# A change to a kernel

A Trainium2 kernel in raw Bass. Each change is traced through the code before it is run; then its result is given, and at the end why.

## The inputs

From the reference program:

~~~python
D_MODEL = 1024
BATCH = 1
SEQ = 512
DEPTH = 2
CHUNK = 64
N_A = max(1, DEPTH // 2)
N_B = DEPTH - N_A
GDN_HEADS = 8
GDN_HEAD_DIM = 128
GDN_WIDTH = GDN_HEADS * GDN_HEAD_DIM
CONV_WIDTH = 4
SB_HEADS = 16
SB_HEAD_DIM = 64
SB_WIDTH = SB_HEADS * SB_HEAD_DIM
Q_BLOCK = 128
EPS = 1e-6
DEPTH_2 = 1
HEAD_DIM = 64
MIX_WIDTH = D_MODEL
FOURIER_WIDTH = MIX_WIDTH // 2
ATTN_WIDTH = MIX_WIDTH - FOURIER_WIDTH
N_FOURIER_GROUPS = FOURIER_WIDTH // HEAD_DIM
N_SLOTS = ATTN_WIDTH // HEAD_DIM
DILATED_CONFIGS = ((128, 1), (512, 4), (2048, 16))
N_CFG = len(DILATED_CONFIGS)
N_ATTN_HEADS = N_SLOTS * N_CFG
QKV_WIDTH = N_ATTN_HEADS * HEAD_DIM
IN_WIDTH = 2 * FOURIER_WIDTH + 3 * QKV_WIDTH + ATTN_WIDTH
SPLIT_POINTS = tuple(int(p) for p in np.cumsum([FOURIER_WIDTH, FOURIER_WIDTH, QKV_WIDTH, QKV_WIDTH, QKV_WIDTH]))
NORM_EPS = 1e-6
MASK_VALUE = -1e30
_drawn_inputs = setup_inputs
def setup_inputs(seed=0):
    out = dict(first_inputs(seed))
    for name, value in second_inputs(seed + 1).items():
        if name != "x":
            out[name + "_2"] = value
    return out
def setup_inputs(seed=0):
    import zlib
    import numpy as np
    out = dict(_drawn_inputs(seed))
    spreads = {}
    factors = {'norm_g': 7.386,
     'b_ada': 2.792,
     'o_gain_a': 8.0,
     'kv_norm_g': 8.0,
     'b_ada_kv': 8.0,
     'k_gain': 8.0,
     'q_gain_b': 8.0,
     'norm_w_2': 6.51,
     'q_norm_w_2': 8.0,
     'k_norm_w_2': 8.0}
    for name, (base, spread) in spreads.items():
        noise = np.random.default_rng([zlib.crc32(name.encode()), seed]).standard_normal(out[name].shape)
        drawn = base * np.exp(spread * noise) if base else spread * noise
        out[name] = __import__('jax').numpy.asarray(drawn.astype(out[name].dtype))
    for name, factor in factors.items():
        out[name] = (out[name] * factor).astype(out[name].dtype)
    return out
~~~

## The kernel

This version passes the check below. Parts that the changes do not touch are left out, as marked.

~~~python
from contextlib import ExitStack
import numpy as np
import concourse.bass as bass
from concourse import mybir
F32 = mybir.dt.float32
F32R = mybir.dt.float32r
BF16 = mybir.dt.bfloat16
I32 = mybir.dt.int32
ALU = mybir.AluOpType
ACT = mybir.ActivationFunctionType
LN_EXP = "natural_log_exp_and_others"
T, D = 512, 1024
KD = D // 128
NT = T // 128
HG, CH = 8, 64
HB = 16
HS, NCLS = 8, 4
EPS = 1e-6
BIG = 1e30
LEVELS = [2, 4, 8, 16, 32]
_C = {}
_at = 0
for _name, _n in (("ident", 128), ("ones", 128), ("onesbd", 128), ("tri", 128), ("half0", 128), ("half1", 128),
                  ("decmask", 128), ("m1t", 128), ("lev", 64 * len(LEVELS)), ("negtri", 128), ("negones", 128), ("strict", 128),
                  ("band", 128), ("eps", 1), ("first32", 1)):
    _C[_name] = (_at, _at + _n)
    _at += _n
N_CST = _at
def constants():
# ... lines 30 to 33 left out
    def put(name, v):
        cst[:, _C[name][0]:_C[name][1]] = v
# ... lines 36 to 38 left out
    put("tri", same & (p <= c))
    put("half0", np.broadcast_to(p < CH, (128, 128)))
    put("half1", np.broadcast_to(p >= CH, (128, 128)))
    put("decmask", np.where(same & (p <= c), 0.0, -BIG))
    put("m1t", (p // 2 == c // 2) & (p < c))
# ... lines 44 to 51 left out
    put("eps", EPS)
    put("first32", p % 32 == 0)
    def dft(n):
        angle = 2 * np.pi * (np.outer(np.arange(n), np.arange(n)) % n) / n
        return np.cos(angle) / np.sqrt(n), np.sin(angle) / np.sqrt(n)
    cs, ss = dft(T)
    dft_t = np.stack([cs, ss], 1).astype(np.float32)
# ... lines 59 to 70 left out
    bias = np.stack([np.where(d[:, None, :] >= 0, -slopes[None, :, None] * d[:, None, :], -BIG)
                     for d in (dist_a, dist_b)])
    return {"cst": cst, "dft_t": dft_t, "dft_d": dft_d, "pick": pick.reshape(8, 512),
            "bias": bias.astype(np.float32)}
def mixer_stack(nc, x, c, norm_g, w_ada, b_ada, w_in_a, conv_w_a, a_log_a, dt_bias_a, o_gain_a, w_out_a,
                kv_norm_g, w_ada_kv, b_ada_kv, w_kv, k_gain, w_in_b, q_gain_b, w_out_b, norm_w_2, w_in_2,
                q_norm_w_2, k_norm_w_2, w_fourier_2, w_out_2, cst, dft_t, dft_d, pick, bias, out):
    ctx = ExitStack()
    with ctx:
        def sb(name, shape, dt=F32, scope=None):
            return (scope or ctx).enter_context(nc.sbuf_tensor(name, shape, dt))
        def sem(name):
            return ctx.enter_context(nc.semaphore(name))
        xT = sb("xT", [128, KD, T])
        raw = sb("raw", [128, 2, 2048])
        cs = sb("cs", [128, N_CST])
        cols1 = sb("cols1", [128, 104])
        cols2 = sb("cols2", [128, 122])
        mods = sb("mods", [128, 64])
        amul = sb("amul", [128, 3, KD])
        cact = sb("cact", [128, KD])
        arow = sb("arow", [128, 256])
        qcol = sb("qcol", [128, 16])
        gt = sb("gt", [128, 16, 32])
        bandbf = sb("bandbf", [128, 2, 128], BF16)
        nmx = sb("nmx", [128, 2, 4, HS])
        sme = sb("sme", [128, 2, 4, HS])
        def C(name):
            return cs[:, _C[name][0]:_C[name][1]]
        ident, ones, onesbd, tri = C("ident"), C("ones"), C("onesbd"), C("tri")
        epsc = C("eps")
        with ExitStack() as scope:
            whi = sb("whi", [128, 2, 2048], F32R, scope)
            wlo = sb("wlo", [128, 2, 2048], F32R, scope)
            with ExitStack() as s2:
                work4 = sb("work4", [128, 4, 512], F32, s2)
                tmpu = sb("tmpu", [128, 2, 512], F32, s2)
                rbuf = sb("rbuf", [128, 2, 512], F32, s2)
            with ExitStack() as s2:
                att = sb("att", [128, 3, 1280], F32, s2)
            with ExitStack() as s2:
                sc2 = sb("sc2", [128, 2, 512], F32, s2)
                p2 = sb("p2", [128, 2, 512], F32, s2)
# ... lines 114 to 128 left out
        hold = sb("hold", [128, 12288])
        assert hold is not None
        with ExitStack() as A:
            with ExitStack() as s2:
# ... lines 133 to 136 left out
            with ExitStack() as s2:
                XT = sb("XT", [128, HG, NT, 128], F32, s2)
# ... lines 139 to 155 left out
            V = sb("V", [128, NT, HG, 128], F32, A)
# ... lines 157 to 184 left out
                gf = sb("gf", [128, 4, T], F32, s2)
                pf = sb("pf", [128, NT, 2, 512], F32, s2)
                dfts = sb("dfts", [128, NT, 2, 512], F32, s2)
                wfs = sb("wfs", [64, 8, 64], F32, s2)
                dds = sb("dds", [64, 2, 128], F32, s2)
                wbd = sb("wbd", [128, 4, 2, 128], F32, s2)
            qB = sb("qB", [128, 8, T], F32, Cc)
            with ExitStack() as s2:
                st8 = sb("st8", [8, 8, T], F32, s2)
            kB = sb("kB", [128, 8, T], F32, Cc)
            with ExitStack() as s2:
                kA = sb("kA", [128, 4, T], F32, s2)
                vA = sb("vA", [128, 5, 512], F32, s2)
            with ExitStack() as s2:
                vB = sb("vB", [128, NCLS, 2, 512], F32, s2)
                picks = sb("picks", [8, 4, 128], F32, s2)
            pad_c = sb("pad_c", [128, 18 * 256], F32, Cc)
            biast = sb("biast", [128, 2, 2, 256], F32, Cc)
            vst = sb("vst", [128, 2, 512], F32, Cc)
        ps = ctx.enter_context(nc.psum_tensor("ps", [128, 8, 512], F32))
        dense = [ps[:, b, :] for b in range(4)]
        modps, modrow = ps[:, 7, 0:64], ps[:, 7, 128:384]
        baps = ps[:, 6, :]
        w2q, w2k, w2v = 1024, 2560, 4096
        blocks = ([(w_in_a[0], 512 * i, "ch") for i in range(6)] + [(w_in_a[0], 3072 + 512 * i, "t") for i in range(2)]
                  + [(w_out_a[0], 512 * i, "ch") for i in range(2)]
                  + [(w_kv, 512 * i, "ch") for i in range(2)] + [(w_kv, 1024 + 512 * i, "t") for i in range(2)]
                  + [(w_in_b[0], 512 * i, "ch") for i in range(4)] + [(w_out_b[0], 512 * i, "ch") for i in range(2)]
                  + [(w_in_2, 0, "ch"), (w_in_2, 512, "ch"), (w_in_2, 5632, "ch"),
                     (w_in_2, w2q, "ch"), (w_in_2, w2k, "ch"), (w_in_2, w2v, "t"),
                     (w_in_2, w2q + 512, "ch"), (w_in_2, w2q + 1024, "ch"),
                     (w_in_2, w2k + 512, "ch"), (w_in_2, w2k + 1024, "ch"),
                     (w_in_2, w2v + 512, "t"), (w_in_2, w2v + 1024, "t")]
                  + [(w_out_2, 512 * i, "t") for i in range(2)])
        (D_QKV, D_Z, D_OUTA, D_KB, D_VB, D_QB, D_ZB, D_OUTB, D_U, D_GF, D_GA, D_QA2, D_KA2, D_VA2, D_QB2, D_KB2, D_VB2,
         D_OUT2) = (0, 6, 8, 10, 12, 14, 16, 18, 20, 21, 22, 23, 24, 25, 26, 28, 30, 32)
        ada = ([(w_ada[0], 512 * i) for i in range(6)] + [(w_ada[1], 512 * i) for i in range(6)]
               + [(w_ada_kv, 512 * i) for i in range(4)])
        EARLY = 4
        order = ([("dense", d) for d in range(D_OUTA)]
                 + [("ada", a) for a in range(EARLY, 16)] + [("dense", d) for d in range(D_OUTA, len(blocks))])
        load_of = {what: r for r, what in enumerate(order)}
        def raw_ch(s):
            return raw[:, s, :].rearrange("p (k n) -> p k n", k=KD)
        def early(u):
            return (ada_a if u < 4 else ada_b)[:, u % 4, :].rearrange("p (k n) -> p k n", k=KD)
        halves = [sum(kind == "t" for _, _, kind in blocks[:d]) for d in range(len(blocks))]
        def unit_used(eng, d, s):
            if blocks[d][2] == "ch":
                eng.wait_ge(dense_full, 4 * d + 2 * s + 2)
            elif s == 0:
                eng.wait_ge(half_done, halves[d] + 1)
            else:
                eng.wait_ge(dense_full, 4 * d + 4)
        def unit(buf, s, kind):
            return buf[:, s, :].rearrange("p (k n) -> p k n", k=KD if kind == "ch" else KD // 2)
        SQ_A, SQ_GDN, SQ_B, SQ_KB, SQ_QB, SQ_C, SQ_QA2, SQ_KA2, SQ_QB2, SQ_KB2 = 0, 8, 24, 32, 40, 48, 56, 60, 64, 72
        G_A, G_GDN, G_B, G_KB, G_QB, G_C, G_QA2, G_KA2, G_QB2, G_KB2 = 0, 1, 17, 18, 26, 34, 35, 39, 43, 51
        def ssbank(g):
            return ps[:, 4 + g % 2, :]
        (cst_loaded, rows_loaded, x_loaded, small_loaded, cols_full, cols_ready, cact_ready, xt_full, xt_ready,
         ada_done, mods_ready, sq_ready, sq_used, ss_read, r_ready, u_ready, hhi_ready, hlo_ready, wba_split,
         ba_full) = (sem(n) for n in (
             "cst_loaded", "rows_loaded", "x_loaded", "small_loaded", "cols_full", "cols_ready", "cact_ready",
             "xt_full", "xt_ready", "ada_done", "mods_ready", "sq_ready", "sq_used", "ss_read", "r_ready", "u_ready",
             "hhi_ready", "hlo_ready", "wba_split", "ba_full"))
        ada_loaded = [sem(f"ada_loaded{u}") for u in range(2 * EARLY)]
        raw_loaded = [sem(f"raw_loaded{s}") for s in range(2)]
        hi_ready, lo_ready, half_done, dense_full = (sem(n) for n in ("hi_ready", "lo_ready", "half_done", "dense_full"))
# ... lines 254 to 271 left out
        (fc_loaded, wf_full, wbd_done, pf_full, pf_done, f_full, yf_done, va_zero, sco_full,
         sco_done, exp_done, pt_full, pt_done, wv_full, n_done, st_full, st_done, mixw_act, mixw_dve, pk_full, mixp_done,
         mixhi_done, mixlo_done, out2_done, stored) = (sem(n) for n in (
             "fc_loaded", "wf_full", "wbd_done", "pf_full", "pf_done", "f_full", "yf_done", "va_zero", "sco_full", "sco_done", "exp_done", "pt_full", "pt_done", "wv_full", "n_done", "st_full",
             "st_done", "mixw_act", "mixw_dve", "pk_full", "mixp_done", "mixhi_done", "mixlo_done", "out2_done", "stored"))
        bf_ready, mixt_done, row_done, mod_full = (sem(n) for n in ("bf_ready", "mixt_done", "row_done", "mod_full"))
        bat_done = sem("bat_done")
        v_moved = [sem(f"v_moved{s}") for s in range(2)]
# ... lines 280 to 283 left out
        def even(ap, b):
            return ap.rearrange("p i (n two b) -> p i n two b", two=2, b=b)[:, :, :, 0, :]
        def odd(ap, b):
            return ap.rearrange("p i (n two b) -> p i n two b", two=2, b=b)[:, :, :, 1, :]
        @block.sync
        def _(sp):
            def raw_free(r, s):
                what, n = order[r - 1]
                sp.wait_ge(ada_done if what == "ada" else lo_ready, 2 * n + s + 1)
            def load(r):
                what, n = order[r]
                for s in range(2):
                    if r:
                        raw_free(r, s)
                    if what == "dense" and blocks[n][2] == "t":
                        w, col, _ = blocks[n]
                        src = w[512 * s:512 * s + 512, col:col + 512].rearrange("(k p) n -> p k n", p=128)
                        dst = unit(raw, s, "t")
                    else:
                        w, col = ada[n] if what == "ada" else blocks[n][:2]
                        src = w[:, col + 256 * s:col + 256 * s + 256].rearrange("(k p) n -> p k n", p=128)
                        dst = raw_ch(s)
                    sp.dma_start(dst, src).then_inc(raw_loaded[s], 16)
            sp.dma_start(xnat[:, :, :], x[0].rearrange("(i p) n -> p i n", p=128)).then_inc(x_loaded, 16)
            for u in range(2 * EARLY):
                sp.dma_start(early(u), w_ada[0][:, 256 * u:256 * u + 256].rearrange("(k p) n -> p k n", p=128)
                             ).then_inc(ada_loaded[u], 16)
            load(0)
            with sp.Fori(1, 6) as i:
                for s in range(2):
                    sp.wait_ge(lo_ready, i * 2 + (s - 1))
                    src = w_in_a[0][:, bass.ds(i * 512 + 256 * s, 256)].rearrange("(k p) n -> p k n", p=128)
                    sp.dma_start(raw_ch(s), src).then_inc(raw_loaded[s], 16)
            for r in range(load_of["dense", 6], len(order)):
                load(r)
            for b in range(2):
                for t in range(NT):
                    sp.wait_ge(out2_done, 4 * b + t + 1)
                    sp.dma_start(out[0, 128 * t:128 * t + 128, 512 * b:512 * b + 512],
                                 qB[:, 4 * b + t, :]).then_inc(stored, 16)
            sp.wait_ge(stored, 16 * 2 * NT)
        @block.gpsimd
        def _(pool):
            def split_lo(d, s):
                pool.wait_ge(hi_ready, 2 * d + s + 1)
                pool.tensor_tensor(wlo[:, s, :], raw[:, s, :], whi[:, s, :].bitcast(F32),
                                   ALU.subtract).then_inc(lo_ready, 1)
# ... lines 331 to 337 left out
            for d in (D_Z, D_Z + 1):
                for s in range(2):
                    split_lo(d, s)
            identb = ident.unsqueeze(1).broadcast_to([128, 4, 128])
            def restore(p, lv, s):
                pool.tensor_copy(yib[:, s, lv % 2, :, :], identb).then_inc(yi_init, 1)
# ... lines 344 to 362 left out
            for t in range(NT):
                z = zs[:, t, :].rearrange("p (h n) -> p h n", h=HG)
                pool.tensor_tensor(z, z, ogain[:, :].unsqueeze(1).broadcast_to([128, HG, 128]),
                                   ALU.mult).then_inc(gz_done, 1)
            pool.wait_ge(gate_act, 9)
            for j in range(1, 2 * NT - 1):
                for g in range(2):
                    hs = slice(4 * g, 4 * g + 4)
                    pool.wait_ge(s_done, 2 * (j - 1) + g + 1)
                    decay = gt[:, 12 + j % 2, 8 * (j // 2) + 4 * g:8 * (j // 2) + 4 * g + 4]
                    pool.tensor_tensor(Sgl[:, hs, :], Sst[:, hs, :], decay.unsqueeze(2).broadcast_to([128, 4, 128]),
                                       ALU.mult).then_inc(sg_done, 1)
            for d in range(D_OUTA, D_OUTB):
# ... lines 376 to 387 left out
        def _(act):
            A = nc.scalar.activation
            def rowdma(dst, src):
                act.dma_start(dst, src).then_inc(rows_loaded, 16)
            def as_rows(v, k):
                return v.rearrange("(r p) -> r p", r=k)
            act.dma_start(cs[:, :], cst).then_inc(cst_loaded, 16)
            rowdma(rows[0:8, 0, :], as_rows(c[0], 8))
# ... lines 396 to 411 left out
            def split_hi(d, s):
                act.wait_ge(raw_loaded[s], 16 * (load_of["dense", d] + 1))
                if d:
                    unit_used(act, d - 1, s)
                A(whi[:, s, :], raw[:, s, :], ACT.Copy).then_inc(hi_ready, 1)
            def square(n, src):
                if n >= 4:
                    act.wait_ge(sq_used, n - 3)
                A(work4[:, n % 4, :], src, ACT.Square).then_inc(sq_ready, 1)
# ... lines 421 to 433 left out
            def root(g, summed, width):
                act.wait_ge(sq_used, summed)
                if g >= 2:
                    r_used(g - 2)
                A(rbuf[:, g % 2, :], ssbank(g), ACT.Ln, scale=1.0 / width, bias=epsc).then_inc(ss_read, 1)
                act.wait_ge(ss_read, g + 1)
                A(rbuf[:, g % 2, :], rbuf[:, g % 2, :], ACT.Exp, scale=-0.5).then_inc(r_ready, 1)
            def norm_hi(n, dst, shift):
                act.wait_ge(u_ready, n + 1)
                if shift is None:
                    A(dst, tmpu[:, n % 2, :], ACT.Copy).then_inc(hhi_ready, 1)
                else:
                    A(dst, tmpu[:, n % 2, :], ACT.Identity, bias=shift).then_inc(hhi_ready, 1)
            act.wait_ge(cols_ready, 1)
            A(cact[:, :], cols1[:, 0:8], ACT.Silu).then_inc(cact_ready, 1)
            nc.scalar.preload_act_table_set(LN_EXP)
            for k in range(KD):
# ... lines 451 to 462 left out
            def qkv_block(i):
                for s in range(2):
                    act.wait_ge(raw_loaded[s], (i + (load_of["dense", 0] + 2)) * 16)
                    act.wait_ge(dense_full, i * 4 + (2 * s + 2))
                    A(whi[:, s, :], raw[:, s, :], ACT.Copy).then_inc(hi_ready, 1)
                    for j in (2 * s, 2 * s + 1):
                        act.wait_ge(conv_done, i * 4 + (j + 1))
                        A(qkvT[:, bass.ds(i * 4 + j, 1), :].rearrange("p a n -> p (a n)"), work4[:, j, :],
                          ACT.Silu).then_inc(silu_done, 1)
# ... lines 472 to 475 left out
            def qk_norms(t0):
                for t in range(t0, t0 + 4):
                    square(SQ_GDN + t, qkvT[:, t, :])
                for t in range(t0, t0 + 4):
                    root(G_GDN + t, SQ_GDN + t + 1, 1)
            def z_silu(b):
                for t in range(NT):
                    act.wait_ge(dense_full, 4 * (D_Z + b) + t + 1)
                    A(zs[:, t, 512 * b:512 * b + 512], dense[t], ACT.Silu).then_inc(zs_done, 1)
# ... lines 485 to 556 left out
            def y_hi(i):
                for g in range(2):
                    n = 2 * i + g
                    act.wait_ge(y_tp, n + 1)
                    A(yA_hi[:, 4 * g:4 * g + 4, 128 * i:128 * i + 128],
                      ps[:, 6 + g, :].rearrange("p (h n) -> p h n", h=4), ACT.Copy).then_inc(yhi_done, 1)
# ... lines 563 to 571 left out
            def next_hi(d, s):
                if d + 1 < len(blocks):
                    split_hi(d + 1, s)
            def out_squares(d, base, n):
                for s in range(2):
                    next_hi(d, s)
                    for j in (2 * s, 2 * s + 1):
                        act.wait_ge(res_done, n + j + 1)
                        square(base + (n + j) % 8, xT[:, (n + j) % 8, :])
# ... lines 581 to 588 left out
            def row_squares(d, sq, src, n):
                for s in range(2):
                    next_hi(d, s)
                    for j in (2 * s, 2 * s + 1):
                        act.wait_ge(kq_done, n + j + 1)
                        square(sq + j, src(j))
            def roots(g, sq):
                for j in range(4):
                    root(g + j, sq + j + 1, 64)
            def copies(d, dst, done, func):
                for s in range(2):
                    next_hi(d, s)
                for j in range(4):
                    act.wait_ge(dense_full, 4 * d + j + 1)
                    A(dst(j), dense[j], func).then_inc(done, 1)
# ... lines 604 to 636 left out
            def head_logs(n):
                a = att[:, n % 3, :]
                act.wait_ge(qk_full, n + 1)
                if n >= 3:
                    act.wait_ge(pv_full, n - 2)
                A(a, logits(n % 2), ACT.Abs).then_inc(abs_done, 1)
                act.wait_ge(abs_done, n + 1)
                A(a, a, ACT.Exp, scale=-1.0).then_inc(e_done, 1)
                act.wait_ge(e_done, n + 1)
                A(a, a, ACT.Ln, bias=1.0).then_inc(l_done, 1)
            def head_weights(n):
                act.wait_ge(sfx_full, n + 1)
                A(att[:, n % 3, :], logits(n % 2), ACT.Exp).then_inc(wt_done, 1)
            def logits(s):
                return ps[:, 3 * s:3 * s + 3, :].rearrange("p b n -> p (b n)")[:, 0:1280]
            def yb_hi(kt):
                act.wait_ge(yb_done, kt + 1)
                A(yB_hi[:, kt, :], ybt[:, kt % 2, :], ACT.Copy).then_inc(ybhi_done, 1)
# ... lines 655 to 679 left out
            def v_tile(n, d, t, moves):
                act.wait_ge(dense_full, 4 * d + t + 1)
                if n >= 2:
                    act.wait_ge(v_moved[n % 2], v_count[n])
                A(vst[:, n % 2, :], dense[t], ACT.Copy).then_inc(v_done, 1)
                act.wait_ge(v_done, 8 + n + 1)
                for dst, src in moves(t, vst[:, n % 2, :]):
                    act.dma_start(dst, src).then_inc(v_moved[n % 2], 16)
            def moves_a(t, src):
                return [(vA[64:128, t, :], src[0:64, :]), (vA[0:64, t + 1, :], src[64:128, :])]
            def moves_b(cfg):
                return lambda t, src: [(vB[32 * t:32 * t + 32, r, cfg, :], src[r:128:4, :]) for r in range(NCLS)]
# ... lines 692 to 706 left out
            def bias_load(grp, hp):
                if hp >= 2:
                    act.wait_ge(sco_done, 32 * grp + 8 * (hp - 1))
                act.dma_start(biast[:, hp % 2, :, :], bias[grp, :, 2 * hp:2 * hp + 2, :]).then_inc(bias_loaded[hp % 2], 16)
# ... lines 711 to 728 left out
            def keep_sum(grp, hp, keep):
                act.wait_ge(wv_full, 16 * grp + 4 * hp + 4)
                A(keep[:, hp, :], ps[:, 6 + hp % 2, :], ACT.Copy).then_inc(n_done, 1)
# ... lines 732 to 777 left out
                act.wait_ge(mixp_done, hp + 1)
                A(mix_hi[:, 4 + hp, :], yst[:, hp % 2, :], ACT.Copy).then_inc(mixhi_done, 1)
            next_hi(D_OUT2, 0)
            next_hi(D_OUT2, 1)
        @block.vector
        def _(dve):
            STT, TT, copy = dve.scalar_tensor_tensor, dve.tensor_tensor, dve.tensor_copy
            dve.wait_ge(cst_loaded, 16)
            copy(bandbf[:, 0, :], ident)
            copy(bandbf[:, 1, :], C("band")).then_inc(bf_ready, 1)
            dve.wait_ge(cols_full, 1)
            copy(cols1[:, :], ps[:, 4, 0:104]).then_inc(cols_ready, 1)
            dve.wait_ge(cols_full, 2)
            copy(cols2[:, :], ps[:, 5, 0:122]).then_inc(cols_ready, 1)
            dve.wait_ge(cols_ready, 2)
            dve.tensor_scalar(qcol[:, 0:1], cols2[:, 121:122], 64.0 ** -0.5, None, ALU.mult).then_inc(bf_ready, 1)
            dve.tensor_scalar(qcol[:, 1:13], cols2[:, 96:108], 64.0 ** -0.5, None, ALU.mult).then_inc(bf_ready, 1)
            dve.wait_ge(wba_split, 1)
            TT(wba_lo[:, :, :], wba[:, :, :], wba_hi[:, :, :].bitcast(F32), ALU.subtract).then_inc(wba_split, 1)
            def ada_row(u):
                dve.wait_ge(ada_done, u + 1)
                copy(arow[:, :], modrow).then_inc(row_done, 1)
            for u in range(8):
                ada_row(u)
            dve.wait_ge(mod_full, 8)
            TT(mods[:, 0:16], modps[:, 0:16], cols1[:, 24:40], ALU.add).then_inc(mods_ready, 1)
            dve.wait_ge(mods_ready, 1)
            STT(amul[:, 0, :], mods[:, 8:16], 1.0, cols1[:, 8:16], ALU.add, ALU.mult).then_inc(mods_ready, 1)
            def norm(n0, g, mul, shift, hi, lo):
                dve.wait_ge(r_ready, g + 1)
                def low(k):
                    dve.wait_ge(hhi_ready, n0 + k + 1)
                    dve.wait_ge(u_ready, n0 + k + 1)
                    if shift is None:
                        TT(lo[:, k, :], tmpu[:, k % 2, :], hi[:, k, :].bitcast(F32), ALU.subtract).then_inc(hlo_ready, 1)
                    else:
                        STT(lo[:, k, :], tmpu[:, k % 2, :], mods[:, shift + k:shift + k + 1],
                            hi[:, k, :].bitcast(F32), ALU.add, ALU.subtract).then_inc(hlo_ready, 1)
                for k in range(KD):
                    if n0 + k >= 2:
                        dve.wait_ge(hlo_ready, n0 + k - 1)
                    STT(tmpu[:, k % 2, :], xT[:, k, :], mul[:, k:k + 1], rbuf[:, g % 2, :],
                        ALU.mult, ALU.mult).then_inc(u_ready, 1)
# ... lines 821 to 825 left out
            def conv_tile(i, j):
                y, src = work4[:, j, :], dense[j]
                def tap(n):
                    return cols2[:, bass.ds(i * 4 + (24 * n + j), 1)]
                dve.wait_ge(dense_full, i * 4 + (j + 1))
                dve.tensor_scalar(y, src, tap(3), None, ALU.mult).then_inc(conv_step, 1)
                for n in (1, 2):
                    dve.wait_ge(conv_step, i * 12 + (3 * j + n))
                    STT(y[:, n:], src[:, 0:T - n], tap(3 - n), y[:, n:], ALU.mult, ALU.add).then_inc(conv_step, 1)
                dve.wait_ge(conv_step, i * 12 + (3 * j + 3))
                STT(y[:, 3:], src[:, 0:T - 3], tap(0), y[:, 3:], ALU.mult, ALU.add).then_inc(conv_done, 1)
# ... lines 837 to 843 left out
            dve.wait_ge(ba_full, 1)
            copy(bat[:, :], ps[0:16, 6, :]).then_inc(bat_done, 1)
            def lengths(t0, t1):
                for t in range(t0, t1):
                    dve.wait_ge(r_ready, G_GDN + t + 1)
                    STT(qkvT[:, t, :], qkvT[:, t, :], 128.0 ** -0.5 if t < HG else 1.0, rbuf[:, (G_GDN + t) % 2, :],
                        ALU.mult, ALU.mult).then_inc(qkn_done, 1)
            dve.wait_ge(silu_done, 24)
            lengths(0, 4)
            def heads(ap):
                return ap.rearrange("p (i h) -> p i h", h=HG)
            ba = baps[:, 0:64].rearrange("p (i n) -> p i n", n=16)
            dve.wait_ge(ba_full, 2)
            dve.wait_ge(small_loaded, 64)
            TT(heads(gt[:, 0, :]), ba[:, :, 8:16], dtb[:, :].unsqueeze(1).broadcast_to([128, NT, HG]),
               ALU.add).then_inc(gate_dve, 1)
            copy(heads(gt[:, 1, :]), ba[:, :, 0:8]).then_inc(gate_dve, 1)
            dve.wait_ge(gate_act, 5)
            STT(gt[:, 15, :], gt[:, 0, :], 0.0, gt[:, 4, :], ALU.max, ALU.add).then_inc(gate_dve, 1)
            dve.wait_ge(gate_dve, 3)
            STT(heads(gt[:, 5, :]), heads(gt[:, 15, :]), -1.0, gt[:, 14, 0:8].unsqueeze(1).broadcast_to([128, NT, HG]),
                ALU.mult, ALU.mult).then_inc(gate_dve, 1)
            dve.tensor_scalar(gt[:, 3, :], gt[:, 3, :], 1.0, None, ALU.add).then_inc(gate_dve, 1)
# ... lines 867 to 871 left out
            dve.wait_ge(gate_pe, 4)
            copy(gt[:, 7, :], baps[:, 64:96]).then_inc(gate_dve, 1)
            dve.wait_ge(gate_dve, 8)
            TT(gt[:, 8, :], baps[:, 96:128], gt[:, 7, :], ALU.subtract).then_inc(gate_dve, 1)
            copy(gt[:, 12, :], baps[:, 128:160]).then_inc(gate_dve, 1)
            copy(gt[:, 13, :], baps[:, 160:192]).then_inc(gate_dve, 1)
            lengths(8, 16)
            rows_left = list(range(8, 32))
            def filler_row():
                if rows_left:
                    ada_row(rows_left.pop(0))
# ... lines 883 to 887 left out
                    def per_token(slot):
                        return heads(gt[:, slot, :])[:, :, h].unsqueeze(2).broadcast_to([128, NT, 128])
# ... lines 890 to 931 left out
            while rows_left:
                ada_row(rows_left.pop(0))
            dve.wait_ge(mod_full, 32)
            TT(mods[:, 16:64], modps[:, 16:64], cols1[:, 40:88], ALU.add).then_inc(mods_ready, 1)
            dve.wait_ge(mods_ready, 3)
            STT(amul[:, 1, :], mods[:, 56:64], 1.0, cols1[:, 88:96], ALU.add, ALU.mult).then_inc(mods_ready, 1)
            STT(amul[:, 2, :], mods[:, 32:40], 1.0, cols1[:, 16:24], ALU.add, ALU.mult).then_inc(mods_ready, 1)
            def gated(i):
                for g in range(2):
                    n = 2 * i + g
                    dve.wait_ge(or_done, 2 * n + 2)
                    dve.wait_ge(gz_done, i + 1)
                    for k in range(4):
                        h = 4 * g + k
                        m = STT(osb[:, h, :], osb[:, h, :], nmx[:, 0, g, k:k + 1], zs[:, i, 128 * h:128 * h + 128],
                                ALU.mult, ALU.mult)
                    m.then_inc(y_done, 1)
            def y_low(i):
                for g in range(2):
                    n = 2 * i + g
                    dve.wait_ge(yhi_done, n + 1)
                    ys = (slice(None), slice(4 * g, 4 * g + 4), slice(128 * i, 128 * i + 128))
                    TT(yA_lo[ys], ps[:, 6 + g, :].rearrange("p (h n) -> p h n", h=4), yA_hi[ys].bitcast(F32),
                       ALU.subtract).then_inc(ylo_done, 1)
            dve.wait_ge(w_evac, HG)
            for j in range(2 * NT):
# ... lines 958 to 965 left out
                if j < 2 * NT - 1:
                    for g in range(2):
# ... lines 968 to 970 left out
                        if j == 0:
                            copy(Sst[:, hs, :], su).then_inc(s_done, 1)
                        else:
                            dve.wait_ge(sg_done, 2 * (j - 1) + g + 1)
# ... lines 975 to 983 left out
            def residual(d, n, gate):
                for j in range(4):
                    m = (n + j) % 8
                    dve.wait_ge(dense_full, 4 * d + j + 1)
                    STT(xT[:, m, :], dense[j], mods[:, gate + m:gate + m + 1], xT[:, m, :],
                        ALU.mult, ALU.add).then_inc(res_done, 1)
# ... lines 990 to 994 left out
            def raw_rows(d, n, dst, classes=False):
                for j in range(4):
                    dve.wait_ge(dense_full, 4 * d + j + 1)
                    if classes:
                        copy(dst(j).rearrange("p (r a) -> p r a", r=NCLS),
                             dense[j].rearrange("p (a r) -> p r a", r=NCLS)).then_inc(kq_done, 1)
                    else:
                        copy(dst(j), dense[j]).then_inc(kq_done, 1)
            def gained(g, n, dst, gain):
                for j in range(4):
                    dve.wait_ge(r_ready, g + j + 1)
                    dve.wait_ge(kq_done, n + j + 1)
                    STT(dst(j), dst(j), gain(j), rbuf[:, (g + j) % 2, :], ALU.mult, ALU.mult).then_inc(kqn_done, 1)
# ... lines 1008 to 1014 left out
            def logits(s):
                return ps[:, 3 * s:3 * s + 3, :].rearrange("p b n -> p (b n)")[:, 0:1280]
            def yb(kt):
                dve.wait_ge(pv_full, 2 * kt + 2)
                if kt == 0:
                    dve.wait_ge(gate_done, 8)
                if kt >= 2:
                    dve.wait_ge(yblo_done, kt - 1)
                TT(ybt[:, kt % 2, :], ps[:, 6 + kt % 2, :], zsT[:, kt, :], ALU.mult).then_inc(yb_done, 1)
            def yb_low(kt):
                dve.wait_ge(ybhi_done, kt + 1)
                dve.wait_ge(yb_done, kt + 1)
                TT(yB_lo[:, kt, :], ybt[:, kt % 2, :], yB_hi[:, kt, :].bitcast(F32), ALU.subtract).then_inc(yblo_done, 1)
# ... lines 1028 to 1059 left out
            def window_scores(grp):
# ... lines 1061 to 1076 left out
                def transposed(n):
                    dve.wait_ge(pt_full, 16 * grp + n + 1)
                    if n >= 2:
                        dve.wait_ge(wv_full, 16 * grp + n - 1)
                    copy(pT2[:, n % 2, :], ps[:, 4 + n % 2, :]).then_inc(pt_done, 1)
                for n in range(16):
                    scores(n)
# ... lines 1084 to 1099 left out
            def mix_low(m, src):
                dve.wait_ge(mixhi_done, m + 1)
                TT(mix_lo[:, m, :], src, mix_hi[:, m, :].bitcast(F32), ALU.subtract).then_inc(mixlo_done, 1)
# ... lines 1103 to 1106 left out
            for b in range(4):
                dve.wait_ge(st_full, b + 1)
                if b < 2:
                    copy(st8[:, b, :], ps[0:8, b, :]).then_inc(st_done, 1)
                else:
                    copy(st8[:, b, :].rearrange("p (a r) -> p r a", r=NCLS),
# ... lines 1113 to 1144 left out
            for b in range(2):
                for t in range(NT):
                    dve.wait_ge(dense_full, 4 * (D_OUT2 + b) + t + 1)
                    copy(qB[:, 4 * b + t, :], dense[t]).then_inc(out2_done, 1)
        @block.tensor
        def _(pe):
            mm = pe.matmul
            def bank_free(d, j):
# ... lines 1153 to 1184 left out
                elif d == D_OUT2:
                    pe.wait_ge(mixp_done, 4)
                else:
                    pe.wait_ge(out2_done, j + 1)
            def three(out, pairs, start=True, stop=True):
                n = 3 * len(pairs)
                for which, (a, b) in enumerate(((0, 0), (0, 1), (1, 0))):
                    for k, (l, r) in enumerate(pairs):
                        at = which * len(pairs) + k
                        last = mm(out, l[a], r[b], start=start and at == 0, stop=stop and at == n - 1)
                return last
            def products_ch(s, m, h):
                hi, lo = unit(whi, s, "ch"), unit(wlo, s, "ch")
                cols = slice(128 * m, 128 * m + 128)
                return three(dense[2 * s + m], [((hi[:, k, cols], lo[:, k, cols]), (h[0][:, k, :], h[1][:, k, :]))
                                                for k in range(KD)])
            def dense_unit(d, s, h, residual=None):
                kind = blocks[d][2]
                pe.wait_ge(lo_ready, 2 * d + s + 1)
                if kind == "ch":
                    for m in range(2):
                        bank_free(d, 2 * s + m)
                        products_ch(s, m, h).then_inc(dense_full, 1)
                    return
                hi, lo = unit(whi, s, "t"), unit(wlo, s, "t")
                for t in range(NT):
# ... lines 1211 to 1213 left out
                    last = three(dense[t], [((h[0][:, 4 * s + k, ts], h[1][:, 4 * s + k, ts]), (hi[:, k, :], lo[:, k, :]))
                                            for k in range(4)], start=s == 0, stop=s == 1)
                    if s == 1 and residual is not None:
                        for c in range(4):
                            last = mm(dense[t][:, 128 * c:128 * c + 128], xT[:, 4 * residual + c, ts], ident,
# ... lines 1219 to 1226 left out
                for m in range(2):
                    bank_free(d, m)
                for k in range(KD):
                    pe.wait_ge(hhi_ready, n0 + k + 1)
                    for m in range(2):
                        cols = slice(128 * m, 128 * m + 128)
                        mm(dense[m], hi[:, k, cols], h[0][:, k, :], start=k == 0, stop=False)
                        mm(dense[m], lo[:, k, cols], h[0][:, k, :], start=False, stop=False)
                for k in range(KD):
                    pe.wait_ge(hlo_ready, n0 + k + 1)
                    for m in range(2):
                        last = mm(dense[m], hi[:, k, 128 * m:128 * m + 128], h[1][:, k, :],
                                  start=False, stop=k == KD - 1)
                        if k == KD - 1:
                            last.then_inc(dense_full, 1)
            def dense_block(d, h):
                for s in range(2):
                    dense_unit(d, s, h)
            def ada_columns(u):
                pe.wait_ge(row_done, u + 1)
                for m in range(2):
                    last = mm(modps[:, 2 * u + m:2 * u + m + 1], arow[:, 128 * m:128 * m + 128], C("first32"),
                              start=True, stop=True)
                last.then_inc(mod_full, 1)
            def ada_unit(a, s):
                u = 2 * a + s
                if u not in (0, 8):
                    ada_columns(u - 1)
                if a < EARLY:
                    pe.wait_ge(ada_loaded[u], 16)
                    src = early(u)
                else:
                    pe.wait_ge(raw_loaded[s], 16 * (load_of["ada", a] + 1))
                    src = raw_ch(s)
                for k in range(KD):
                    last = mm(modrow[32 * (k % 4):32 * (k % 4) + 32, :], cact[:, k:k + 1].broadcast_to([128, 32]),
                              src[:, k, :], start=k < 4, stop=k >= 4)
                last.then_inc(ada_done, 1)
            def sums(n, g, stat, first=True, last=True):
                pe.wait_ge(sq_ready, n + 1)
                if first and g >= 2:
                    pe.wait_ge(ss_read, g - 1)
                mm(ssbank(g), stat, work4[:, n % 4, :], start=first, stop=last).then_inc(sq_used, 1)
            def norm_sums(n0, g, ks):
                for k in ks:
                    sums(n0 + k, g, ones, k == 0, k == KD - 1)
            def head_sums(n0, g0):
                for j in range(4):
                    sums(n0 + j, g0 + j, onesbd)
            pe.wait_ge(cst_loaded, 16)
            pe.wait_ge(rows_loaded, 16 * 13)
            pe.transpose(ps[:, 4, 0:104], rows[0:104, 0, :], ident[0:104, 0:104]).then_inc(cols_full, 1)
            pe.transpose(ps[:, 5, 0:122], rows[0:122, 1, :], ident[0:122, 0:122]).then_inc(cols_full, 1)
            pe.wait_ge(x_loaded, 16)
            pe.wait_ge(cols_ready, 2)
            for k in range(KD):
                if k >= 4:
                    pe.wait_ge(xt_ready, k - 3)
                for i in range(NT):
                    last = pe.transpose(dense[k % 4][:, 128 * i:128 * i + 128], xnat[:, i, 128 * k:128 * k + 128], ident)
# ... lines 1287 to 1291 left out
            for a in range(4):
                for s in range(2):
                    ada_unit(a, s)
            ada_columns(7)
            hA = (hA_hi, hA_lo)
            first_unit(D_QKV, hA, 0)
# ... lines 1298 to 1304 left out
            def gdn_sums(t0):
                for t in range(t0, t0 + 4):
                    sums(SQ_GDN + t, G_GDN + t, ones)
# ... lines 1308 to 1326 left out
            def filler():
                if fill:
                    ada_unit(*fill.pop(0))
            for p in range(HG // 2):
                for s in range(2):
# ... lines 1332 to 1335 left out
                    elif s == 0:
                        pe.wait_ge(w_evac, 2 * p)
                    else:
                        pe.wait_ge(k_evac, 2 * h)
                    for i in range(NT):
# ... lines 1341 to 1347 left out
                    if p == 0:
                        pe.wait_ge(zs_done, 8)
                        pe.wait_ge(ss_read, G_B)
                    else:
                        pe.wait_ge(x_evac, 20 * p)
                    for i in range(NT):
# ... lines 1354 to 1370 left out
                for lv, b in enumerate(LEVELS):
                    for s in range(2):
                        h = 2 * p + s
                        pe.wait_ge(x_evac, 20 * p + (s + 1 if lv == 0 else 2 + 4 * (lv - 1) + 2 * s + 2))
                        if lv == 0:
                            pe.wait_ge(nt_done, h + 1)
# ... lines 1377 to 1413 left out
            def y_transposes(i):
                for g in range(2):
                    n = 2 * i + g
                    pe.wait_ge(y_done, n + 1)
                    if i:
                        pe.wait_ge(ylo_done, n - 1)
                    for k in range(4):
                        last = pe.transpose(ps[:, 6 + g, 128 * k:128 * k + 128], osb[:, 4 * g + k, :], ident)
                    last.then_inc(y_tp, 1)
# ... lines 1423 to 1466 left out
            def out_projection(d, h, n0, g):
                dense_block(d, h)
                dense_unit(d + 1, 0, h)
                norm_sums(n0, g, range(4))
                dense_unit(d + 1, 1, h)
                norm_sums(n0, g, range(4, 8))
# ... lines 1473 to 1495 left out
            def logit_cols(s, at, width):
                return ps[:, 3 * s + at // 512, at % 512:at % 512 + width]
            def qk(n):
                s, kt, rs = n % 2, n // 2, slice(64 * (n % 2), 64 * (n % 2) + 64)
                if n >= 2:
                    pe.wait_ge(wt_done, n - 1)
                for j in (0, 1, 3, 2):
                    last = mm(logit_cols(s, off[j], 512 - 128 * j), kTb[rs, kt, 128 * j:128 * j + 128],
                              qTb[rs, kt, 128 * j:512], start=j != 3, stop=True, skip_group_check=True)
                last.then_inc(qk_full, 1)
            def suffix_sums(n):
                s = n % 2
                pe.wait_ge(nlk_masked, n + 1)
                for j in range(NT):
                    for later in range(j, NT):
                        width = 512 - 128 * later
                        mm(logit_cols(s, off[j] + 128 * (later - j), width), C("negtri" if later == j else "negones"),
                           nlk[:, s, off[later]:off[later] + width], start=False, stop=True, skip_group_check=True)
                    last = mm(logit_cols(s, off[j], 128), bandbf[:, 0, :], bandbf[:, 1, :], start=False, stop=True,
                              skip_group_check=True)
                last.then_inc(sfx_full, 1)
            def weighted(n):
                s, kt, rs = n % 2, n // 2, slice(64 * (n % 2), 64 * (n % 2) + 64)
                pe.wait_ge(wt_done, n + 1)
                if kt >= 2 and n % 2 == 0:
                    pe.wait_ge(yb_done, kt - 1)
                for j in range(NT):
                    last = mm(ps[rs, 6 + kt % 2, 128 * j:512], Vb[:, j, 64 * n:64 * n + 64],
                              att[:, n % 3, off[j]:off[j] + 512 - 128 * j], start=j == 0, stop=True, skip_group_check=True)
                last.then_inc(pv_full, 1)
# ... lines 1526 to 1589 left out
                def transposes(n):
                    pe.wait_ge(exp_done, 32 * grp + 2 * n + 2)
                    if n >= 2 or grp:
                        pe.wait_ge(pt_done, 16 * grp + n - 1)
                    for k in range(4):
                        last = pe.transpose(ps[:, 4 + n % 2, 128 * k:128 * k + 128], p2[:, n % 2, 128 * k:128 * k + 128],
                                            ident)
                    last.then_inc(pt_full, 1)
# ... lines 1598 to 1656 left out
_INS = ['x', 'c', 'norm_g', 'w_ada', 'b_ada', 'w_in_a', 'conv_w_a', 'a_log_a', 'dt_bias_a', 'o_gain_a', 'w_out_a',
        'kv_norm_g', 'w_ada_kv', 'b_ada_kv', 'w_kv', 'k_gain', 'w_in_b', 'q_gain_b', 'w_out_b', 'norm_w_2', 'w_in_2',
        'q_norm_w_2', 'k_norm_w_2', 'w_fourier_2', 'w_out_2']
_TABLES = ['cst', 'dft_t', 'dft_d', 'pick', 'bias']
def kernel(**inputs):
# ... lines 1662 to 1666 left out
    for name in _INS + _TABLES:
        a = np.ascontiguousarray(inputs[name] if name in _INS else tables[name])
        arrays[f"in_{name}_dram"] = a
        args.append(nc.dram_tensor(f"in_{name}_dram", a.shape, F32, kind="ExternalInput").ap())
    args.append(nc.dram_tensor("out_0_dram", (1, T, D), F32, kind="ExternalOutput").ap())
# ... lines 1672 to 1675 left out
~~~

## The check

Each version is built for the chip and then run in the instruction-level simulator with its race detector on. The run must end, and the outputs must be finite and agree with the reference within bounds. A version can fail by a data race, a semaphore race, a deadlock, NaN or inf, wrong values, a read of memory that it has not written, or a refusal by the build. The simulator fills memory that was never written with NaN and refuses most reads of bytes that still belong to an earlier tile.

## Change 1, to the kernel above

~~~diff
--- before.py
+++ after.py
@@ -89,7 +89,7 @@
         mods = sb("mods", [128, 64])
         amul = sb("amul", [128, 3, KD])
         cact = sb("cact", [128, KD])
-        arow = sb("arow", [128, 256])
+        arow = sb("arow", [128, 2, 256])
         qcol = sb("qcol", [128, 16])
         gt = sb("gt", [128, 16, 32])
         bandbf = sb("bandbf", [128, 2, 128], BF16)
@@ -203,7 +203,7 @@
             vst = sb("vst", [128, 2, 512], F32, Cc)
         ps = ctx.enter_context(nc.psum_tensor("ps", [128, 8, 512], F32))
         dense = [ps[:, b, :] for b in range(4)]
-        modps, modrow = ps[:, 7, 0:64], ps[:, 7, 128:384]
+        modps = ps[:, 7, 0:64]
         baps = ps[:, 6, :]
         w2q, w2k, w2v = 1024, 2560, 4096
         blocks = ([(w_in_a[0], 512 * i, "ch") for i in range(6)] + [(w_in_a[0], 3072 + 512 * i, "t") for i in range(2)]
@@ -226,6 +226,8 @@
         load_of = {what: r for r, what in enumerate(order)}
         def raw_ch(s):
             return raw[:, s, :].rearrange("p (k n) -> p k n", k=KD)
+        def modrow(u):
+            return ps[:, 7 if u >= 2 * EARLY else 6 + u % 2, 128:384]
         def early(u):
             return (ada_a if u < 4 else ada_b)[:, u % 4, :].rearrange("p (k n) -> p k n", k=KD)
         halves = [sum(kind == "t" for _, _, kind in blocks[:d]) for d in range(len(blocks))]
@@ -305,6 +307,8 @@
                         dst = raw_ch(s)
                     sp.dma_start(dst, src).then_inc(raw_loaded[s], 16)
             sp.dma_start(xnat[:, :, :], x[0].rearrange("(i p) n -> p i n", p=128)).then_inc(x_loaded, 16)
+            sp.wait_ge(x_loaded, 16)
+            sp.wait_ge(rows_loaded, 16 * 13)
             for u in range(2 * EARLY):
                 sp.dma_start(early(u), w_ada[0][:, 256 * u:256 * u + 256].rearrange("(k p) n -> p k n", p=128)
                              ).then_inc(ada_loaded[u], 16)
@@ -796,7 +800,9 @@
             TT(wba_lo[:, :, :], wba[:, :, :], wba_hi[:, :, :].bitcast(F32), ALU.subtract).then_inc(wba_split, 1)
             def ada_row(u):
                 dve.wait_ge(ada_done, u + 1)
-                copy(arow[:, :], modrow).then_inc(row_done, 1)
+                if u >= 2:
+                    dve.wait_ge(mod_full, u - 1)
+                copy(arow[:, u % 2, :], modrow(u)).then_inc(row_done, 1)
             for u in range(8):
                 ada_row(u)
             dve.wait_ge(mod_full, 8)
@@ -1245,12 +1251,12 @@
             def ada_columns(u):
                 pe.wait_ge(row_done, u + 1)
                 for m in range(2):
-                    last = mm(modps[:, 2 * u + m:2 * u + m + 1], arow[:, 128 * m:128 * m + 128], C("first32"),
+                    last = mm(modps[:, 2 * u + m:2 * u + m + 1], arow[:, u % 2, 128 * m:128 * m + 128], C("first32"),
                               start=True, stop=True)
                 last.then_inc(mod_full, 1)
             def ada_unit(a, s):
                 u = 2 * a + s
-                if u not in (0, 8):
+                if u > 2 * EARLY:
                     ada_columns(u - 1)
                 if a < EARLY:
                     pe.wait_ge(ada_loaded[u], 16)
@@ -1259,9 +1265,11 @@
                     pe.wait_ge(raw_loaded[s], 16 * (load_of["ada", a] + 1))
                     src = raw_ch(s)
                 for k in range(KD):
-                    last = mm(modrow[32 * (k % 4):32 * (k % 4) + 32, :], cact[:, k:k + 1].broadcast_to([128, 32]),
+                    last = mm(modrow(u)[32 * (k % 4):32 * (k % 4) + 32, :], cact[:, k:k + 1].broadcast_to([128, 32]),
                               src[:, k, :], start=k < 4, stop=k >= 4)
                 last.then_inc(ada_done, 1)
+                if 0 < u < 2 * EARLY:
+                    ada_columns(u - 1)
             def sums(n, g, stat, first=True, last=True):
                 pe.wait_ge(sq_ready, n + 1)
                 if first and g >= 2:
~~~

### Trace

1. Hunks in diff order.
 - `arow` goes from [128, 256] to [128, 2, 256]; SBUF, 1 KiB more per partition.
 - `modps = ps[:, 7, 0:64]` stays, and the constant `modrow` is removed.
 - `def modrow(u)` is added: bank 7 for u >= 8, otherwise bank 6 + u % 2, columns 128:384.
 - `sp` gains `wait_ge(x_loaded, 16)` and `wait_ge(rows_loaded, 16 * 13)` ahead of the early loads.
 - `ada_row(u)` gains a wait on `mod_full` >= u - 1 for u >= 2, and copies `modrow(u)` to `arow` slot u % 2.
 - `ada_columns(u)` reads `arow` slot u % 2 and still writes `modps`.
 - `ada_unit`: the leading `ada_columns(u - 1)` now runs only for u > 8.
 - `ada_unit`: matmuls write `modrow(u)`; a trailing `ada_columns(u - 1)` is added for 0 < u < 8, after the `ada_done` increment.

2. Space and shapes. The growth is 1024 bytes per partition; the full SBUF total cannot be formed because allocations are left out. `arow[:, u % 2, :]` is [128, 256], matching `modrow(u)` at [128, 256]. `arow[:, u % 2, 128 * m:128 * m + 128]` is a [128, 128] stationary operand as before. The output `modrow(u)[32 * (k % 4):...]` is 32 partitions by 256 fp32, inside one 2 KiB bank: columns 128:384 end at byte 1536. All legal.

3. New SP waits. Could they block for ever? `x_loaded` is raised by the DMA that SP issued just before. `rows_loaded` is raised 16 at a time by `rowdma` on the ACT queue, and the tensor stream already does `pe.wait_ge(rows_loaded, 16 * 13)`, so 208 is reachable. The row DMAs stand at the head of the ACT stream, behind only the `cs` load in the printed lines; some of that list is left out. No printed ACT wait precedes them, so no cycle with SP appears.

4. The `arow` slots. `ada_row(u)` overwrites the slot that `ada_columns(u - 2)` read. Its wait is `mod_full` >= u - 1, and columns 0..u-2 make exactly u - 1 increments. At u = 2: `mod_full` >= 1, columns(0) done. At u = 7: `mod_full` >= 6, columns(5) done. At u = 10: `mod_full` >= 9, columns(8) done. The reverse direction: `ada_columns(u)` waits `row_done` >= u + 1. Slot reuse is ordered.

5. Can those waits deadlock? Tensor order is now unit 0, unit 1, columns 0, unit 2, columns 1, ..., unit 7, columns 6, then the explicit `ada_columns(7)`. DVE order is row 0, row 1, row 2 (needs columns 0), and so on. Columns 0 needs row 0, which needs unit 0. Row 7 needs unit 7 and columns 5, both earlier than columns 6 on the tensor queue. Unit 8 has no leading columns call since 8 > 8 is false, and columns(7) has run. Unit 9 leads with columns(8), needing row 8, which needs unit 8 and `mod_full` >= 7. The chain advances; no cycle.

6. Overwriting a row before its copy. Unit 2 writes bank 6, last used by unit 0; columns(0), after unit 1, waited `row_done` >= 1, so row 0 is copied. Unit 3 writes bank 7 columns 128:384, last used by unit 1; columns(1), after unit 2, waited `row_done` >= 2. Units 4 to 7 repeat this. Unit 8 writes bank 7 after columns(7) waited `row_done` >= 8. The row bytes themselves are safe.

7. Flags. Within a unit, `start=k < 4` opens each of the four quadrants and k = 4..7 accumulates there. No columns matmul falls between k = 0 and k = 7, since the trailing call comes after the loop. A columns matmul with start clears bank 7 bits but not data, and the row accumulation is already complete. Values in `modps` from earlier columns stay, because clearing touches bits only. Arithmetic is intact.

8. Now the banks rather than bytes. Question: does any tensor write enter a bank that DVE may be reading? `modps` is always in bank 7. `modrow(1)` is `ps[:, 7, 128:384]`, since 6 + 1 % 2 = 7. After unit 1 the tensor stream runs `last.then_inc(ada_done, 1)`, reaching `ada_done` = 2, then `ada_columns(0)`, whose only wait is `row_done` >= 1. It writes `modps[:, 0:1]` and `modps[:, 1:2]`, bank 7, all 128 partitions.

9. The DVE side of the same moment. `ada_row(0)` copies bank 6 and raises `row_done` to 1. `ada_row(1)` waits `ada_done` >= 2; `if u >= 2` is false, so no `mod_full` wait. It then reads `ps[:, 7, 128:384]`, 128 partitions, raising `row_done` to 2. Columns(0) needs only `row_done` 1, met by row 0. Hence the DVE read of bank 7 and the tensor write to bank 7 are both released by the end of unit 1 and nothing orders one against the other. The columns are disjoint (0:2 against 128:384), yet the Trainium skill's PSUM page says a tensor write and a Vector read in one bank and quadrant collide even at disjoint columns, with wrong read data and an error; protection has to go by bank and quadrant.

10. Is the overlap actual, not just permitted? The unit 1 load is a separate DMA and unit 1 is eight 256-column matmuls, so row 0 is most likely copied before unit 1 ends. Then `row_done` is already 1 when the tensor stream reaches columns(0), and it proceeds at once, just as `ada_done` = 2 frees the 256-element copy. If row 0 were late, DVE would finish row 0, raise `row_done` and start row 1, again freeing both sides together.

11. Middle and last trips. u = 2: unit in bank 6, columns(1) waits `row_done` >= 2, so the bank 7 read is finished while DVE reads bank 6 for row 2: clean. u = 3: row 3 reads bank 7 after `mod_full` >= 2, that is columns 0 and 1; columns(2) waits `row_done` >= 3 and writes bank 7 beside it: exposed again. u = 5 and u = 7 repeat it with columns(4) and columns(6). Even trips are clean, odd trips collide.

12. The earlier form for comparison: columns(u - 1) ran before unit u, so row u could not be read until after that write, as `ada_done` followed it on the in-order tensor queue. Moving the call behind the increment removed that ordering for odd u.

13. Bank 6 itself. Later printed users are `ba` products and `bat`; columns(7) waits `row_done` >= 8, which covers rows 0, 2, 4, 6 before those begin on the tensor queue. For u >= 8 the leading columns call restores the old order in bank 7. Both places hold.

14. Weighing. Bytes, slots, counts and progress hold; the fault is the unordered bank 7 pair of row 1's DVE copy and columns(0)'s tensor write, the earliest in the program and repeated at u = 3, 5 and 7. The forecast is a PSUM bank conflict reported as a race. The remaining doubt is whether the detector judges PSUM by bank or only by bytes.

Verdict before the run: it fails with a data race (chance of passing: 8 in 100).

### Result

The version failed with a data race.

~~~text
PsumBankConflict: PSUM bank conflict (core 0): DVE READ(ps) and the earlier PE WRITE(ps) both use PSUM bank 7, partitions 0-31, and nothing orders them: the earlier instruction is PE instruction #60 and engine DVE is only synchronized with PE instructions through #58.
Prior Instruction I-4164 :  PE Matmult out=[dt.float32@ps_set+3585:[[4096, 128], [1, 1]]] in=[dt.float32@cs_set+1857:[[1858, 128], [1, 1]], dt.float32@arow_set+128:[[512, 128], [1, 128]]] start_tensor_calc=True stop_tensor_calc=True tile_size=(128, 128) tile_position=(0, 0)  update:S[mod_full]++1
Current Instruction I-2381 : DVE TensorCopy wait:S[ada_done]>=2 out=[dt.float32@arow_set+256:[[512, 128], [1, 256]]] in=[dt.float32@ps_set+3712:[[4096, 128], [1, 256]]]  update:S[row_done]++1
~~~

## Trying a fix

Steps 8 and 9 found it. DVE's wait `ada_done` >= 2 marks row 1's copy at `ps` offset 3712, bank 7 column 128; PE #60, raising `mod_full` from `arow` offset 128, is the second matmul of `ada_columns(0)`. Only PE through #58 is ordered before that copy.

~~~diff
--- before.py
+++ after.py
@@ -228,5 +228,5 @@
             return raw[:, s, :].rearrange("p (k n) -> p k n", k=KD)
         def modrow(u):
-            return ps[:, 7 if u >= 2 * EARLY else 6 + u % 2, 128:384]
+            return ps[:, 7 if u >= 2 * EARLY else 6 - u % 2, 128:384]
         def early(u):
             return (ada_a if u < 4 else ada_b)[:, u % 4, :].rearrange("p (k n) -> p k n", k=KD)
~~~

Early rows now alternate between banks 6 and 5, so the trailing columns write bank 7 beside no early row copy; u = 1, 3, 5 and 7 are all cured. Bank 5's `cols2` copy precedes the tensor wait `cols_ready` >= 2, and its later sums follow `row_done` >= 8. `G_A` uses bank 4. No space or count changes. The remaining risk is a left-out use of bank 5 near the early units, or a fault hidden behind this one. Chance of passing: 88 in 100.

The patched version passed the check.

The run confirms that banks 6 and 5 for the early rows clear the reported conflict and raise no new one in the simulator; the patched version was not run on a chip. The patch cures the fault: DVE's early row copies leave the bank of `modps`, with no wait added and the trailing `ada_columns` kept. It takes columns 128:384 of bank 5 for the early phase. That no other use of bank 5 falls in that phase cannot be read from the printed lines, since some are left out; for that the text rests on the passing check.

## Why change 1 failed

The deciding rule is one engine at a time in a PSUM bank and quadrant, even at disjoint columns; it is in the message and in the Trainium skill's PSUM page. Before the change, the columns call stood ahead of the unit whose increment DVE waits for, on the same tensor queue. By that page an actual overlap on a chip raises an error and can return wrong read data, so a run on a chip can go wrong too.

The trace in hindsight. Steps 8 and 9 decided it and hold. The result settles step 14's doubt: the detector judges by bank, as the columns are disjoint.

Step 13 is false in one place: "For u >= 8 the leading columns call restores the old order in bank 7". Under `if u > 2 * EARLY` unit 8 has no leading call, as steps 1 and 5 say; there the explicit `ada_columns(7)` ahead of it keeps the order, so the step's conclusion stands. Its list of later printed users of bank 6 is also incomplete, since `y_transposes` and `weighted` write that bank too.

Step 3 rests partly on left-out ACT lines, and step 10's timing of the load is a guess that the finding does not need.

To carry over. When a matmul group is moved behind the semaphore increment that releases another engine's PSUM read, list the bank and quadrant of both accesses, not their columns, for each parity of the loop index.
